# A change to a kernel

A Trainium2 kernel in raw Bass. Each change is traced through the code before it is run; then its result is given, and at the end why.

## The inputs

From the reference program:

~~~python
D_MODEL = 1024
BATCH = 1
SEQ = 512
DEPTH = 4
CHUNK = 64
QBLOCK = 128
ROPE_THETA = 10000.0
NORM_EPS = 1e-6
N_MIXERS = 3
A_HEADS = 8
A_QK_DIM = 64
A_V_DIM = 2 * A_QK_DIM
A_WIDTH = A_HEADS * A_V_DIM
A_QK_WIDTH = A_HEADS * 2 * A_QK_DIM
A_IN = 2 * A_QK_WIDTH + A_WIDTH + A_WIDTH
B_WIDTH = D_MODEL
B_CONV = 31
B_IN = 3 * B_WIDTH
C_HEADS = 8
C_NOPE = 128
C_ROPE = 64
C_QK = C_NOPE + C_ROPE
C_V = 128
C_Q_LORA = 256
C_KV_LORA = 128
C_WIDTH = C_HEADS * C_V
C_IN = C_Q_LORA + C_KV_LORA + C_ROPE + C_WIDTH
N_A = (DEPTH + 2) // 3
N_B = (DEPTH + 1) // 3
N_C = DEPTH // 3
DEPTH_2 = 2
GRID_W = 64
CTX_LEN = 256
N_EVEN = (DEPTH_2 + 1) // 2
N_ODD = DEPTH_2 // 2
EPS = 1e-6
CHUNK_2 = 128
D_A = D_MODEL
A_GROUPS = 8
A_GROUP_DIM = D_A // A_GROUPS
D_B = D_MODEL
HYENA_ORDER = 2
SHORT_CONV = 3
FILTER_EMB = 33
FILTER_BANDS = (FILTER_EMB - 1) // 2
FILTER_HIDDEN = 64
DECAY_TARGET = 1e-2
FAST_DECAY_PCT = 0.3
SLOW_DECAY_PCT = 1.5
HEAD_DIM = 128
N_HEADS = D_MODEL // HEAD_DIM
def setup_inputs(seed=0):
    out = dict(first_inputs(seed))
    for name, value in second_inputs(seed + 1).items():
        if name != "x":
            out[name + "_2"] = value
    return out
def setup_inputs(seed=0):
    import zlib
    import numpy as np
    out = dict(_drawn_inputs(seed))
    spreads = {}
    factors = {'b_b_in': 3.141,
     'b_conv_b': 2.937,
     'b_ln_b': 4.838,
     'c_norm_g': 4.516,
     'c_cq_norm_g': 7.579,
     'c_ckv_norm_g': 4.888,
     'c_q_norm_g': 6.356,
     'c_k_norm_g': 6.575,
     'gmlp_ln_g_2': 3.204,
     'gmlp_ln_b_2': 3.15,
     'gmlp_b_s_2': 193.39}
    for name, (base, spread) in spreads.items():
        noise = np.random.default_rng([zlib.crc32(name.encode()), seed]).standard_normal(out[name].shape)
        drawn = base * np.exp(spread * noise) if base else spread * noise
        out[name] = __import__('jax').numpy.asarray(drawn.astype(out[name].dtype))
    for name, factor in factors.items():
        out[name] = (out[name] * factor).astype(out[name].dtype)
    return out
~~~

## The kernel

This version passes the check below. Parts that the changes do not touch are left out, as marked.

~~~python
import math
from contextlib import ExitStack
import numpy as np
import concourse.bass as bass
from concourse import mybir
F32 = mybir.dt.float32
F32R = mybir.dt.float32r
BF16 = mybir.dt.bfloat16
ALU = mybir.AluOpType
ACT = mybir.ActivationFunctionType
AX = mybir.AxisListType
P = 128
D = 1024
KT = D // P
LAT = 512
CTX = 256
TOK = LAT + CTX
# ... lines 18 to 24 stand in the diff
FF = 2816
FF_TILES = FF // P
FF_PARTS = [(0, 8), (8, 8), (16, 6)]
CONV = 31
UP_COLS = 2 * 1536 + 2048
def layout(entries):
    at, out = 0, {}
# ... lines 32 to 35 left out
VEC, VEC_COLS = layout(
# ... lines 37 to 45 left out
class Signal:
    def __init__(self, sem):
        self.sem, self.base = sem, 0
    def at(self, n):
        return n + self.base
class Uses:
    def __init__(self, bank=(0,) * 8, pairs=0, guard=(None, None), splits=0):
        self.bank, self.pairs, self.guard, self.splits = list(bank), pairs, list(guard), splits
    def copy(self):
        return Uses(self.bank, self.pairs, self.guard, self.splits)
    def free(self, b, n=0):
        return n + (self.bank[b] + 1)
    def full(self, b, n=0):
        return n + (self.bank[b] + 2)
    def landed(self, n=0):
        return n * 16 + 16 * (self.pairs + 1)
    def add(self, banks, n=1):
        for b in banks:
            self.bank[b] += n
# ... lines 65 to 68 left out
def cols(buf, start, n, rows=slice(None)):
    return buf[rows, bass.ds(start, n)]
def loop(engine, n, body, first=0):
# ... lines 72 to 76 left out
class Core:
    def __init__(self, nc, ctx):
        self.nc, self.ctx, self.counts_of, self.uses, self.places = nc, ctx, {}, Uses(), 0
        self.X = self.sb("X", KT * TOK)
        self.vec = self.sb("vec", VEC_COLS)
        self.con = self.sb("con", CON_COLS)
        self.slot = [self.sb(f"slot{s}", SLOT) for s in range(2)]
        self.mod = self.sb("mod", 192)
        self.root = self.sb("root", TOK)
        self.rstd = self.sb("rstd", TOK)
        self.ps = [ctx.enter_context(nc.psum_tensor(f"bank{b}", [P, BANK], F32)) for b in range(8)]
        self.filled = [ctx.enter_context(nc.semaphore(f"filled{b}")) for b in range(8)]
        self.drained = [ctx.enter_context(nc.semaphore(f"drained{b}")) for b in range(8)]
        self.high = [ctx.enter_context(nc.semaphore(f"slot_high{s}")) for s in range(2)]
        self.low = [ctx.enter_context(nc.semaphore(f"slot_low{s}")) for s in range(2)]
        self.landed = [ctx.enter_context(nc.semaphore(f"landed{s}")) for s in range(2)]
    def sb(self, name, width, ctx=None, rows=P, dt=F32, side="left"):
        self.places += 1
        return (ctx or self.ctx).enter_context(self.nc.sbuf_tensor(f"{name}_{self.places}", [rows, width], dt,
                                                                   side=side))
# ... lines 97 to 101 left out
    def named(self, name):
        if name not in self.counts_of:
            self.counts_of[name] = Signal(self.ctx.enter_context(self.nc.semaphore(name)))
        return self.counts_of[name]
# ... lines 106 to 120 left out
    def __init__(self, weight, first, pairs, kt=KT, width=256, ranges=LATENT, tokens=0):
        self.weight, self.first, self.pairs, self.kt, self.width = weight, first, pairs, kt, width
        self.fetched, self.halved = False, []
        self.ranges, self.tokens, self.tiles = ranges, tokens, width // P
        if tokens:
            half = tokens // 2
            self.used = [4 * s * (half > 2) + 2 * s * (half == 2) + j for s in range(2) for j in range(half)]
            self.last = [self.used[half - 1], self.used[2 * half - 1]]
        else:
            self.used = [self.bank(s, t, r) for s in range(2) for t in range(self.tiles) for r in range(len(ranges))]
            self.last = [self.bank(s, self.tiles - 1, len(ranges) - 1) for s in range(2)]
    def bank(self, s, t, r=0):
# ... lines 133 to 149 left out
        loop(sp, self.pairs, rest, first=1)
# ... lines 151 to 183 left out
    def each(self, k, engine, u, body, close=True):
# ... lines 185 to 194 left out
    def __init__(self, k, ctx, stride, tiles=KT, ring=True):
        self.stride = stride
        self.high = k.sb("high", tiles * stride, ctx, dt=F32R)
        self.low = k.sb("low", tiles * stride, ctx, dt=F32R)
        if ring:
            self.whole = k.sb("whole", 4 * BANK, ctx)
            self.ring = [self.whole[:, x * BANK:(x + 1) * BANK] for x in range(4)]
    def tile(self, kt, c, n):
        at = slice(kt * self.stride + c, kt * self.stride + c + n)
# ... lines 204 to 207 left out
    def __init__(self, operand, places, make=None, source=None, shift=None, await_made=None):
        self.operand, self.places, self.make, self.source, self.shift = operand, places, make, source, shift
        self.await_made = await_made
# ... lines 211 to 244 left out
        return dict(tile_high=n, tile_low=n, **({"tile_made": n} if self.make and not self.await_made else {}))
# ... lines 246 to 266 left out
        loop(sp, self.pairs, rest, first=1)
# ... lines 268 to 345 left out
def drive(k, engine, u, split, work, begun=False, unrolled=False, follow=None):
    starts = []
    for phase, _ in work:
# ... lines 349 to 358 left out
    for p, (phase, _) in enumerate(work):
# ... lines 360 to 380 left out
    def __init__(self, ranges, gain, shift=None):
        self.ranges, self.gain, self.shift = ranges, gain, shift
# ... lines 383 to 430 left out
        return dict(squares=n, root_ready=len(self.ranges), rstd_ready=len(self.ranges), normed=n,
                    **({"shifted": n} if self.shift else {}))
class SplitNorm:
    def __init__(self, operand, ranges, gain, shift=None, phase=None, summed=False, given=False):
        self.operand, self.ranges, self.phase, self.summed, self.given = operand, ranges, phase, summed, given
        self.order = [(kt, r) for kt in range(KT) for r in range(len(ranges))]
        self.gain = gain
        self.feed = Feed(operand, [(kt, *ranges[r]) for kt, r in self.order], make=self.make,
                         shift=(lambda y: shift(self.order[y][1], self.order[y][0])) if shift else None)
    def make(self, y, dst):
        (kt, r), (_, c, n) = self.order[y], self.feed.places[y]
# ... lines 442 to 445 left out
    def full(self, u, r):
        return u.full(7 - r, -1 if self.summed else 0)
# ... lines 448 to 458 left out
        for y, (kt, r) in enumerate(self.order):
# ... lines 460 to 475 left out
        for y, (kt, r) in enumerate(self.order):
# ... lines 477 to 517 left out
    def __init__(self, ring, ranges):
        self.operand, self.ranges, self.summed, self.given = ring, ranges, False, False
        self.order = [(kt, r) for kt in range(KT) for r in range(len(ranges))]
# ... lines 521 to 547 left out
        return dict(root_ready=r, rstd_ready=r, squares=n, square_added=n - r)
class Ring:
    def __init__(self, tile):
        self.ring = [tile[:, x * BANK:(x + 1) * BANK] for x in range(4)]
class TailSquares:
    def __init__(self, k, ctx, ring, phase):
        self.k, self.ring, self.phase = k, ring, phase
        self.sum = k.sb("square_sum", LAT, ctx)
        self.squared, self.added = k.named("tail_squared"), k.named("tail_added")
# ... lines 557 to 584 left out
        return dict(tail_squared=KT, tail_added=5)
class Conditioning:
    def __init__(self, k, ctx, w, lit_rows, tiles, kinds, plan, fetch_at=None, raw=None, first=False, after=None, junk=None,
                 queue=""):
        self.k, self.weight, self.tiles, self.kinds, self.plan = k, w["mod"], list(tiles), kinds, plan
        self.fetch_at, self.after = fetch_at, after
        self.unlit, self.lit_rows, self.first = w["cond_wide"], lit_rows, first
# ... lines 592 to 598 left out
        self.cond_in, self.lit, self.lit_stored, self.spread, self.summed = (k.named(n) for n in (
            queue + "cond_landed", "cond_lit", "cond_stored", "mod_spread", "mod_summed"))
# ... lines 601 to 619 left out
    def sum_tile(self, dve, n):
# ... lines 621 to 627 left out
        for kind in self.kinds:
            last, at = kind == self.kinds[-1], 2 * self.tiles[n] + kind
            if not last and n:
                dve.wait_ge(self.spread.sem, self.spread.at(n))
            dve.tensor_tensor_reduce(raw if last else self.junk, raw, self.cond[:, kind * D:(kind + 1) * D], 1.0,
                                     k.v("mod_b", self.tiles[n]), ALU.mult, ALU.add, k.mod[:, at:at + 1])\
               .then_inc(self.summed.sem if last else self.spread.sem, 1)
# ... lines 635 to 647 left out
        for slot, count in enumerate(self.plan):
# ... lines 649 to 661 left out
    def counts(self):
        n = len(self.tiles)
        counts = {self.queue + "cond_landed": 16, "mod_spread": n * (len(self.kinds) - 1), "mod_summed": n}
        counts.update({f"{self.queue}mod_landed{x}": 16 * n // self.RAW for x in range(self.RAW)})
        return dict(counts, cond_lit=1, cond_stored=16) if self.first else counts
def gains(k, dve, gain, layer, which, kinds):
    name = ("n1", "n2")[which]
    for kind in kinds:
        at = (layer * 48 + (8 + 24 * which)) * 2 + kind
# ... lines 671 to 673 left out
def load_constants(k, src):
    nc = k.nc
    loaded, vec_in = k.named("loaded"), k.named("vectors_loaded")
    with nc.Block() as block:
        @block.sync
        def _(sp):
            sp.dma_start(k.con[:, :], src["con"]).then_inc(loaded.sem, 16)
            sp.dma_start(k.vec[:, :], src["vec"]).then_inc(vec_in.sem, 16)
            sp.dma_start(k.X[:, :], src["x"]).then_inc(loaded.sem, 16)
            sp.wait_ge(loaded.sem, 32)
            sp.wait_ge(vec_in.sem, 16)
        @block.vector
        def _(dve):
# ... lines 687 to 692 stand in the diff
        pool.dma_start(dst, src).then_inc(k.named(f"masks_in{hh}").sem, 16)
def stage_head(k, sp, stage, i, hh):
    staged = k.named(f"head_staged{hh}")
    for dst, src in stage(i, hh):
        sp.dma_start(dst, src).then_inc(staged.sem, 16)
# ... lines 698 to 726 stand in the diff
            u.add([7], 32)
    def pieces(self, n):
        return [(c, min(BANK, n - c)) for c in range(0, n, BANK)]
    def sync(self, k, sp, u):
        self.stage_heads(k, sp, u)
    def pool(self, k, pool):
# ... lines 733 to 776 stand in the diff
                    pe.wait_ge(k.drained[b], u.free(b, x // 2))
                else:
# ... lines 779 to 783 left out
        def outputs(x):
            (i, hh), b = divmod(x // 4, 2), self.t_bank(x)
            pe.wait_ge(k.drained[b], u.full(b, x // 2))
            if self.wide:
                pe.wait_ge(k.drained[7], u.full(7, x))
            pe.wait_ge(k.drained[6], u.free(6, x))
            tiles = self.keys_of(x) // P
            for kt in range(tiles):
# ... lines 792 to 842 stand in the diff
                       .then_inc(mixed.sem, 1)
                    dve.wait_ge(mixed.sem, mixed.at(x + 1))
                dve.reciprocal(self.inv[:, first], self.total[:, first]).then_inc(inv.sem, 1)
        peak(0)
        peak(1)
        for x in range(self.BLOCKS):
            mix(x)
            if x + 2 < self.BLOCKS:
                peak(x + 2)
            if x in self.LOWS_AT:
# ... lines 853 to 869 stand in the diff
                at, use = 0, x // 2
                if piece:
                    b, at, use = 7, (x % 2) * 256, x
# ... lines 873 to 896 stand in the diff
                halve_ahead(k, act, u, "take_high", self.follow, self.HIGHS_AT.index(x))
# ... lines 898 to 905 stand in the diff
    out = SplitPairs(w[f"a_out{j}"], 0, 2)
    with ExitStack() as keep:
# ... lines 908 to 913 stand in the diff
            q_now, k_now = ([[k.sb(f"{n}_now0{m}", LAT, ctx, side="right") for m in range(2)], None] for n in "qk")
            def masks(h):
                return [(x[h][m][64:P, :], w[name]) for x, name in ((q_now, "mask_q"), (k_now, "mask_k")) for m in range(2)]
            def stage(i, hh):
                for m in range(2):
                    rows = slice(64 * hh + 32 * m, 64 * hh + 32 * m + 32)
# ... lines 920 to 923 left out
            project_a(k, w, j, lambda_init, QK, V, G, neg_lam, first, stage, masks(0))
            O = k.sb("a_out", 4 * D, keep)
            with ExitStack() as inner:
                for x, n in ((q_now, "q"), (k_now, "k")):
                    x[1] = [k.sb(f"{n}_now1{m}", LAT, inner) for m in range(2)]
# ... lines 929 to 939 stand in the diff
    with k.nc.Block() as block:
        @block.sync
        def _(sp):
            att.sync(k, sp, u[0])
# ... lines 944 to 958 left out
def evacuate_values(k, engine, V, phase, copy):
    def body(u, i, s):
        for half in range(phase.tokens // 2):
            b = phase.tbank(s, 2 * half)
            engine.wait_ge(k.filled[b], u.full(b, i))
# ... lines 964 to 967 left out
def evacuate_tiles(k, act, dst, phase, func, bias=None):
    def body(u, i, s):
        for t in range(2):
            b = phase.bank(s, t)
            act.wait_ge(k.filled[b], u.full(b, i))
            act.activation(cols(dst, i * (4 * LAT) + (2 * s + t) * LAT, LAT), k.ps[b][:, :], func,
                           **({"bias": bias(i * 4 + (2 * s + t))} if bias else {})).then_inc(k.drained[b], 1)
# ... lines 975 to 979 left out
    steps = k.named("lambda_steps")
    squared, added, paired, rotated = (k.named(n) for n in (
        "head_squared", "head_added", "squares_paired", "heads_rotated"))
# ... lines 983 to 992 left out
        spread = k.sb("spread_exact", 4 * P, ctx, dt=F32R)
        inv = [k.sb(f"head_rstd_{n}", LAT, ctx, dt=F32R) for n in ("high", "low")]
# ... lines 995 to 1161 left out
    def __init__(self, phase, scale=None):
        self.phase, self.scale = phase, scale
    def body(self, k, dve):
        p = self.phase
        def add(u, i, s):
            for t in range(p.tiles):
                f = i * (2 * p.tiles) + (s * p.tiles + t)
                for r, (c, n) in enumerate(p.ranges):
                    b = p.bank(s, t, r)
                    x = cols(k.X, f * TOK + c, n)
                    dve.wait_ge(k.filled[b], u.full(b, i))
                    if self.scale is None:
                        ins = dve.tensor_tensor(x, x, k.ps[b][:, 0:n], ALU.add)
                    else:
                        ins = dve.scalar_tensor_tensor(x, k.ps[b][:, 0:n], self.scale(r, f), x, ALU.mult, ALU.add)
                    ins.then_inc(k.drained[b], 1)
        return add
    def vector(self, k, dve, u):
        add, p = self.body(k, dve), self.phase
# ... lines 1181 to 1185 left out
class Turn:
    def __init__(self, O, OT, gain=None, G=None):
        self.O, self.OT, self.gain, self.G = O, OT, gain, G
# ... lines 1189 to 1212 left out
    def await_all(self, k, engine, u):
        for b in range(4, 8):
            engine.wait_ge(k.drained[b], u.free(b))
class SplitTurn:
    def __init__(self, k, O, operand, gain=None, G=None, scale_vector=None, scale_scalar=None):
        self.k, self.O, self.gain, self.G = k, O, gain, G
        self.scale_vector, self.scale_scalar = scale_vector, scale_scalar
        self.feed = Feed(operand, [(h, 0, LAT) for h in range(N_HEAD)], make=self.make,
                         await_made=self.await_made)
        self.u = k.uses.copy()
# ... lines 1223 to 1233 left out
        k, dve, b, at = self.k, self.dve, 4 + h % 4, slice(h * LAT, (h + 1) * LAT)
# ... lines 1235 to 1250 left out
        self.feed.vector(k, dve)
        u.add([4, 5, 6, 7], 2)
# ... lines 1253 to 1259 stand in the diff
            at = q * D + h * P
            yield O[:, at:at + P], ssq[:, h * 4 + q:h * 4 + q + 1]
    def scale_vector(dve, h):
        for place, factor in places(h, (0, 1)):
            ins = dve.tensor_scalar(place, place, factor, None, ALU.mult)
        ins.then_inc(scaled.sem, 1)
    def scale_scalar(act, h):
        for place, factor in places(h, (2, 3)):
# ... lines 1268 to 1292 stand in the diff
    with ExitStack() as ctx:
        op = Operand(k, ctx, LAT)
        turn = SplitTurn(k, O, op, gain, G, *scale)
        tail = TailSquares(k, ctx, op.ring, res.phase) if follow else None
        mod = side(ctx) if side else None
# ... lines 1298 to 1348 left out
def stage_b(k, w, first, follow, lit):
    out = SplitPairs(w["b_out"], 0, 2)
    with ExitStack() as keep:
        G = k.sb("b_gate", KT * LAT, keep)
        CV = k.sb("b_conv", KT * LAT, keep)
# ... lines 1354 to 1357 left out
    taps, steps = CONV - mine, mine + 2
# ... lines 1359 to 1466 left out
def output_b(k, w, G, CV, out, follow, lit):
# ... lines 1468 to 1472 left out
    with ExitStack() as ctx:
# ... lines 1474 to 1529 left out
        def _(dve):
# ... lines 1531 to 1536 left out
            dve.tensor_scalar(k.rstd[:, 0:LAT], k.ps[6][:, :], EPS, None, ALU.add).then_inc(k.drained[6], 1)
            halve_first(k, dve, u[3], "take_low", out, 0)
            dve.wait_ge(root.sem, root.at(1))
            dve.reciprocal(k.rstd[:, 0:LAT], k.root[:, 0:LAT]).then_inc(inverse.sem, 1)
# ... lines 1541 to 1552 left out
def stage_c(k, w, first, follow, lit):
    out = SplitPairs(w["c_out"], 0, 2)
    with ExitStack() as keep:
        G = k.sb("c_gate", KT * LAT, keep)
        KR = k.sb("c_krope", LAT, keep)
        with ExitStack() as up:
# ... lines 1559 to 1561 left out
            V = k.sb("c_value", 4 * D, keep)
            ctx = keep.enter_context(ExitStack())
            QN, KN, QR = (k.sb(f"c_{n}", width * LAT, ctx) for n, width in (("qn", KT), ("kn", KT), ("qr", 4)))
            qr_now = [k.sb("qr_now0", LAT, ctx)]
            def stage(i, hh):
# ... lines 1567 to 1570 left out
            keys = [(KR[64:P, :], w["mask_k"]), (qr_now[0][64:P, :], w["mask_q"])]
            project_up(k, w, low, weights, QN, KN, QR, KR, V, stage, keys)
        O = k.sb("c_out", 4 * D, keep, side="right")
        with ctx:
            with ExitStack() as inner:
                qr_now.append(k.sb("qr_now1", LAT, inner))
                masks = [keys, [(qr_now[1][64:P, :], w["mask_q"])]]
                def score(pe, i, hh, m, q, c, n, bank, stop):
                    at = (2 * i + hh) * LAT
                    pe.matmul(bank[:, 0:n], QN[:, at + q * P:at + (q + 1) * P], KN[:, at + c:at + c + n],
# ... lines 1581 to 1587 stand in the diff
        project_heads_split(k, O, None, G, Residual(out), follow=follow,
                            side=lambda ctx: Conditioning(k, ctx, w, lit, range(24, 36), (0, 1), (2, 4, 3, 3), 9, V))
def project_low(k, w, KR, G, low_halves, up_halves, low):
    gate = SplitPairs(w["c_in"], 2, 2)
    pieces = [(x * SLOT, min(SLOT, UP_COLS - x * SLOT)) for x in range(3)]
    squared, root, inverse, normed = (k.named(n) for n in ("low_squared", "low_root", "low_inverse", "low_normed"))
# ... lines 1594 to 1596 left out
    with ExitStack() as ctx:
# ... lines 1598 to 1620 left out
        def _(pe):
            norm.tensor(k, pe, u[1])
            low.multiply(k, pe, u[1], op.moving(LATENT), norm.ready(k, pe))
            def add_squares(i, s):
                if i == s == 0:
                    for b, tiles, _ in groups:
                        pe.wait_ge(k.drained[b], u[1].free(b))
                        for y, f in enumerate(tiles):
                            pe.wait_ge(squared.sem, squared.at(f + 1))
# ... lines 1630 to 1634 left out
        def _(act):
            norm.scalar(k, act, u[2])
            x = u[2].copy()
            def take(x, i, s):
                for t in range(2):
                    b, f = low.bank(s, t), 2 * s + t
                    act.wait_ge(k.filled[b], x.full(b))
                    if f < 3:
                        act.activation(op.ring[f], k.ps[b][:, :], ACT.Square).then_inc(squared.sem, 1)
                    place = KR[0:64, :] if f == 3 else L[f]
                    act.activation(place, k.ps[b][0:place.shape[0], :], ACT.Copy).then_inc(k.drained[b], 1)
# ... lines 1646 to 1704 left out
    keys = [product(tile(KN, h), [(2, 3072 + h * P)]) for h in range(N_HEAD)]
# ... lines 1706 to 1714 left out
    squared, added, paired, scaled, rotated = (k.named(n) for n in (
        "head_squared", "head_added", "squares_paired", "rope_key_scaled", "heads_rotated"))
# ... lines 1717 to 1729 left out
        spread = k.slot_high[1][:, 0:11 * P]
        inv = [k.slot_low[1][:, x * LAT:(x + 1) * LAT] for x in range(2)]
# ... lines 1732 to 1958 left out
def feed_forward(k, w, gain, layer, ranges, begun, follow=None, lit=None):
# ... lines 1960 to 2044 left out
    total = FF_TILES * R
# ... lines 2046 to 2052 left out
    loaded, moments, spread_, root, inverse, hat, rows, mixed = (k.named(n) for n in (
        "loaded", "v_moments", "v_spread", "root_ready", "rstd_ready", "v_normed", "row_term", "mix_step"))
# ... lines 2055 to 2057 left out
        V = k.sb("g_v", tiles * D, ctx)
# ... lines 2059 to 2061 left out
        inv = k.sb("g_inv", tiles, ctx)
# ... lines 2063 to 2187 left out
    counts = norm.counts()
    counts.update(root_ready=1, rstd_ready=1)
    k.end(u, gated_by_pool=8, loaded=32, v_moments=3 * tiles, v_spread=1, v_normed=tiles, **counts)
def project_half(k, phase, source, op, scale, follow, mod=None):
# ... lines 2192 to 2226 left out
    mid, side = k.named("middle_tap"), k.named("left_tap")
# ... lines 2228 to 2768 left out
def odd_layer(k, w, mod, gain, first, follow):
    out = SplitPairs(w["q_out"], 0, 2)
    with ExitStack() as keep:
        V = k.sb("q_value", (TOK // P) * 256, keep)
        O = k.sb("q_out", 4 * D, keep)
        with ExitStack() as ctx:
            K, Q = k.sb("q_key", 2 * TOK, ctx, side="right"), k.sb("q_query", KT * LAT, ctx, side="right")
            q_now, k_now = [k.sb("q_now0", LAT, ctx, side="right")], [k.sb("k_now0", TOK, ctx, side="right")]
            rows = [slice(0, 64), slice(64, P)]
            def stage(i, hh):
# ... lines 2779 to 2782 left out
            def keys_of(h):
                return [(k_now[h][rows[x], :], K[rows[h], x * TOK:(x + 1) * TOK]) for x in range(2)]
            project_q(k, w, mod, gain, Q, K, V, O, first, stage, keys_of(0))
            with ExitStack() as inner:
                q_now.append(k.sb("q_now1", LAT, inner))
                k_now.append(k.sb("k_now1", TOK, inner))
                keys = [keys_of(h) for h in range(2)]
# ... lines 2790 to 2796 stand in the diff
        project_heads_split(k, O, None, None, Residual(out, gate_of(mod, 1, 0)), follow=follow)
def project_q(k, w, mod, gain, Q, K, V, O, phase, stage, keys):
    phase.used, phase.last = [3, 5], [3, 5]
    squared, added, paired, rotated = (k.named(n) for n in (
# ... lines 2801 to 2805 left out
    banks = [(0, 2), (4, 5), (2, 3), (4, 5), (2, 3)]
    block_of, last_of_group = [0, 1, 2, 0, 1], (2, 4)
    wide = [(0, 0, 0, 2), (0, 1, 1, 1), (1, 0, 0, 3), (2, 0, 1, 2), (0, 0, 0, 4), (1, 0, 1, 3)]
    with ExitStack() as ctx:
        op = Operand(k, ctx, TOK)
        norm = modulated_split(k, op, mod, gain, 1, 0, BOTH, phase)
        spread = k.sb("spread_exact", 3 * P, ctx, dt=F32R)
        rope, spread_in = O[:, 4 * LAT:6 * LAT], O[:, 6 * LAT:6 * LAT + 3 * P]
        cos, sin = rope[:, 0:LAT], rope[:, LAT:2 * LAT]
        inv = [k.sb(f"head_rstd_{n}", TOK, ctx, dt=F32R) for n in ("high", "low")]
# ... lines 2816 to 3161 left out
def host_layout(i):
# ... lines 3163 to 3242 left out
    row = np.repeat(np.arange(LAT // 64), 64).astype(np.float32)
    col = np.tile(np.arange(64), LAT // 64).astype(np.float32)
    inv = (np.float32(10000.0) ** (-np.arange(0, 64, 2, dtype=np.float32) / np.float32(64))).astype(np.float32)
    ang = np.concatenate([row[:, None] * inv, col[:, None] * inv], -1)
    a["rope128"] = np.concatenate([np.tile(np.cos(ang).T, (2, 1)), np.tile(np.sin(ang).T, (2, 1))], 1)
# ... lines 3248 to 3254 stand in the diff
    tables = {n: filter_tables(n) for n in (LAT, CTX)}
    a["z"] = np.concatenate([tables[n][0][:, even_first(n)] for n in (LAT, CTX)], 1)
# ... lines 3257 to 3267 left out
def build(nc, w, out):
    with ExitStack() as ctx:
        k = Core(nc, ctx)
        load_constants(k, w)
        lit = nc.dram_tensor("cond_lit", (P, 2 * D), F32, kind="Internal").ap()
# ... lines 3273 to 3293 left out
~~~

## The check

Each version is built for the chip and then run in the instruction-level simulator with its race detector on. The run must end, and the outputs must be finite and agree with the reference within bounds. A version can fail by a data race, a semaphore race, a deadlock, NaN or inf, wrong values, a read of memory that it has not written, or a refusal by the build. The simulator fills memory that was never written with NaN and refuses most reads of bytes that still belong to an earlier tile.

## Change 1, to the kernel above

~~~diff
--- before.py
+++ after.py
@@ -18,7 +18,7 @@
 BANK = 512
 SLOT = 2048
 EPS = 1e-6
-NEG = -1.0e30
+FAR = 1.0e30
 LATENT = [(0, LAT)]
 BOTH = [(0, LAT), (LAT, CTX)]
 N_HEAD = 8
@@ -687,6 +687,10 @@
             for b in range(8):
                 dve.sem_inc(k.filled[b], 1)
                 dve.sem_inc(k.drained[b], 1)
+            dve.wait_ge(vec_in.sem, 16)
+            for name, n, scale in (("a_qk0", 8, 64), ("a_qk1", 8, 64), ("c_qn", 3, 192), ("q_g", 2, P)):
+                gains = cols(k.vec, VEC[name], n)
+                dve.tensor_scalar(gains, gains, -scale ** -0.5, None, ALU.mult)
     k.counts_of["loaded"].base += 32
 def fill_masks(k, pool, masks, hh):
     for dst, src in masks:
@@ -698,29 +702,39 @@
 class Attention:
     BLOCKS = 32
     HIGHS_AT, LOWS_AT = (24, 26), (26, 28)
-    def __init__(self, k, ctx, maps, keys, scale, stage, score, value, causal, out, neg_lam=None, ssq=None,
+    def __init__(self, k, ctx, maps, keys, stage, score, value, causal, out, neg_lam=None, ssq=None, total=None,
                  order=(2, 1), masks=((), ()), transfers=0, follow=None):
         self.order, self.masks, self.transfers, self.follow = order, masks, transfers, follow
         self.staged_by = 16 * transfers
-        self.maps, self.keys, self.scale, self.stage, self.score = maps, keys, scale, stage, score
+        self.maps, self.keys, self.stage, self.score = maps, keys, stage, score
         self.value, self.causal, self.out, self.neg_lam, self.ssq = value, causal, out, neg_lam, ssq
         most = max(keys)
         self.wide = most > BANK
+        self.per, self.ahead, self.depths = (1, 3, (4, 4)) if maps == 1 else (2, 3, (2, 4))
+        if self.wide:
+            self.per, self.ahead, self.depths = 2, 2, (2, 2)
+        self.rows = (0, 3, 1, 2) if maps == 2 else (0, 1, 2, 3)
         self.prob = [[k.sb(f"prob{p}{m}", most, ctx) for m in range(maps)] for p in range(2)]
         self.mix = [k.sb(f"mix{p}", most, ctx) for p in range(2)] if maps == 2 else [x[0] for x in self.prob]
         self.turned = [k.sb(f"turned{p}", most, ctx) for p in range(2)]
-        self.peak = k.sb("peak", 2 * self.BLOCKS, ctx)
-        self.bias = k.sb("peak_bias", 2 * self.BLOCKS, ctx)
-        self.total = k.sb("total", 2 * self.BLOCKS, ctx)
+        self.least = k.sb("least", 2 * self.BLOCKS, ctx)
+        self.total = k.sb("total", 2 * self.BLOCKS, ctx) if total is None else total
+        self.ratio = k.sb("total_ratio", self.BLOCKS, ctx) if maps == 2 else None
         self.inv = k.sb("inv_total", 2 * self.BLOCKS, ctx)
         self.junk = k.sb("square_junk", P, ctx)
-    def s_banks(self, j):
-        return [2 * (j % 2), 2 * (j % 2) + 1] if self.maps == 2 or self.wide else [2 * (j % 2)]
+    def score_places(self, x):
+        if self.wide:
+            return [(2 * (x % 2) + y, 0) for y in range(2)]
+        if self.maps == 1:
+            return [(x % 4, 0)]
+        return [[(7, 0), (7, P)], [(0, 0), (1, 0)], [(7, 0), (7, 2 * P)], [(2, 0), (3, 0)]][x % 4]
+    def score_banks(self, k, x):
+        n = self.keys_of(x)
+        widths = [m for _, m in self.pieces(n)] if self.wide else [n] * self.maps
+        return [k.ps[b][:, at:at + m] for (b, at), m in zip(self.score_places(x), widths)]
     def t_bank(self, j):
         return 4 + j % 2
     def close(self, u):
-        for b in {b for j in range(2) for b in self.s_banks(j)}:
-            u.add([b], 16)
         u.add([4, 5], 16)
         u.add([6], 32)
         if self.wide:
@@ -733,44 +747,53 @@
         fill_masks(k, pool, self.masks[1], 1)
     def stage_heads(self, k, engine, u):
         staged = [k.named(f"head_staged{hh}") for hh in range(2)]
-        b = self.s_banks(1)[-1]
+        scored = k.named("scores_made")
         for i in range(4):
             for hh in range(2):
                 if (i, hh) == (0, 0):
                     continue
                 if i:
-                    engine.wait_ge(k.filled[b], u.full(b, i * 4 + (2 * hh - 3)))
+                    engine.wait_ge(scored.sem, scored.at(self.per * (8 * i + 4 * hh - 4)))
                 stage_head(k, engine, self.stage, i, hh)
                 if (i, hh) == (2, 1):
                     self.follow.fetch(k, engine, u)
         self.close(u)
+    def row(self, x):
+        return self.rows[x % 4]
+    def slot(self, x):
+        return x - x % 4 + self.row(x)
     def keys_of(self, x):
-        return self.keys[x % 4]
+        return self.keys[self.row(x)]
     def tensor(self, k, pe, u):
         mixed = k.named("probs_ready")
         masked = [k.named(f"masks_in{hh}") for hh in range(2)]
         staged = [k.named(f"head_staged{hh}") for hh in range(2)]
+        scored, taken = k.named("scores_made"), k.named("scores_taken")
         def scores(x):
-            (i, hh), q, n = divmod(x // 4, 2), x % 4, self.keys_of(x)
+            (i, hh), q, n = divmod(x // 4, 2), self.row(x), self.keys_of(x)
             if q == 0 and i == 0 and self.masks[hh]:
                 pe.wait_ge(masked[hh].sem, masked[hh].at(16 * len(self.masks[hh])))
             if q == 0:
                 pe.wait_ge(staged[hh].sem, staged[hh].at((i + 1) * self.staged_by))
-            for b in self.s_banks(x):
-                pe.wait_ge(k.drained[b], u.free(b, x // 2))
+            depth = self.depths[x % 2]
+            if x < depth:
+                for b in sorted({b for b, _ in self.score_places(x)}):
+                    pe.wait_ge(k.drained[b], u.free(b))
+            else:
+                pe.wait_ge(taken.sem, taken.at(self.per * (x - depth + 1)))
+            banks = self.score_banks(k, x)
             if self.wide:
-                for b, (c, m) in zip(self.s_banks(x), self.pieces(n)):
-                    self.score(pe, i, hh, 0, q, c, m, k.ps[b], True).then_inc(k.filled[b], 1)
+                for bank, (c, m) in zip(banks, self.pieces(n)):
+                    self.score(pe, i, hh, 0, q, c, m, bank, True).then_inc(scored.sem, 1)
             else:
-                for m, b in zip(range(self.maps), self.s_banks(x)):
-                    self.score(pe, i, hh, m, q, 0, n, k.ps[b], True).then_inc(k.filled[b], 1)
+                for m, bank in enumerate(banks):
+                    self.score(pe, i, hh, m, q, 0, n, bank, True).then_inc(scored.sem, 1)
         def turn_probs(x):
             b = self.t_bank(x)
             if self.maps == 2:
                 pe.wait_ge(mixed.sem, mixed.at(x + 1))
             else:
-                for sb in self.s_banks(x):
-                    pe.wait_ge(k.drained[sb], u.full(sb, x // 2))
+                pe.wait_ge(taken.sem, taken.at(self.per * (x + 1)))
             for piece, (c, n) in enumerate(self.pieces(self.keys_of(x))):
                 at = 0
                 if piece == 0:
@@ -792,51 +815,45 @@
                 mm = pe.matmul(k.ps[6][:, 0:P], self.turned[x % 2][:, kt * P:(kt + 1) * P], self.value(kt, i, hh),
                                start=kt == 0, stop=kt == tiles - 1)
             mm.then_inc(k.filled[6], 1)
-        scores(0)
-        scores(1)
+        for x in range(self.ahead):
+            scores(x)
         for x in range(self.BLOCKS):
-            if x + 2 < self.BLOCKS and self.maps == 2:
-                scores(x + 2)
+            if x + self.ahead < self.BLOCKS and self.maps == 2:
+                scores(x + self.ahead)
             turn_probs(x)
-            if x + 2 < self.BLOCKS and self.maps == 1:
-                scores(x + 2)
+            if x + self.ahead < self.BLOCKS and self.maps == 1:
+                scores(x + self.ahead)
             if x:
                 outputs(x - 1)
         outputs(self.BLOCKS - 1)
         self.close(u)
     def vector(self, k, dve, u):
-        peaks, biased, mixed, inv = (k.named(n) for n in (
-            "peaks_found", "bias_ready", "probs_ready", "inverse_ready"))
-        chain = k.named("mix_step")
+        found, mixed, inv = (k.named(n) for n in ("least_found", "probs_ready", "inverse_ready"))
+        chain, scored, taken = k.named("mix_step"), k.named("scores_made"), k.named("scores_taken")
         def peak(x):
-            n_b = len(self.s_banks(x))
-            for y, b in enumerate(self.s_banks(x)):
-                n = self.pieces(self.keys_of(x))[y][1] if self.wide else self.keys_of(x)
-                dve.wait_ge(k.filled[b], u.full(b, x // 2))
-                ins = dve.tensor_reduce(self.peak[:, 2 * x + y:2 * x + y + 1], k.ps[b][:, 0:n], AX.X, ALU.max)
-            ins.then_inc(peaks.sem, 1)
-            dve.wait_ge(peaks.sem, peaks.at(x + 1))
+            for y, bank in enumerate(self.score_banks(k, x)):
+                dve.wait_ge(scored.sem, scored.at(self.per * x + (y + 1 if self.wide or x % 2 else self.per)))
+                ins = dve.tensor_reduce(self.least[:, 2 * x + y:2 * x + y + 1], bank, AX.X, ALU.min)
             if self.wide:
-                dve.tensor_tensor(self.peak[:, 2 * x:2 * x + 1], self.peak[:, 2 * x:2 * x + 1],
-                                  self.peak[:, 2 * x + 1:2 * x + 2], ALU.max).then_inc(chain.sem, 1)
+                ins.then_inc(chain.sem, 1)
                 dve.wait_ge(chain.sem, chain.at(x + 1))
-                n_b = 1
-            dve.tensor_scalar(self.bias[:, 2 * x:2 * x + n_b], self.peak[:, 2 * x:2 * x + n_b], -self.scale, None,
-                              ALU.mult).then_inc(biased.sem, 1)
+                ins = dve.tensor_tensor(self.least[:, 2 * x:2 * x + 1], self.least[:, 2 * x:2 * x + 1],
+                                        self.least[:, 2 * x + 1:2 * x + 2], ALU.min)
+            ins.then_inc(found.sem, 1)
         def mix(x):
-            for b in self.s_banks(x):
-                dve.wait_ge(k.drained[b], u.full(b, x // 2))
-            n, first, second = self.keys_of(x), slice(2 * x, 2 * x + 1), slice(2 * x + 1, 2 * x + 2)
+            dve.wait_ge(taken.sem, taken.at(self.per * (x + 1)))
+            n, first, second = self.keys_of(x), *(slice(y, y + 1) for y in (2 * self.slot(x), 2 * self.slot(x) + 1))
             if self.maps == 2:
-                dve.reciprocal(self.inv[:, 2 * x:2 * x + 2], self.total[:, 2 * x:2 * x + 2]).then_inc(inv.sem, 1)
+                dve.reciprocal(self.inv[:, first], self.total[:, second]).then_inc(inv.sem, 1)
                 dve.wait_ge(inv.sem, inv.at(x + 1))
-                dve.tensor_tensor(self.inv[:, second], self.inv[:, second], self.neg_lam[:, 0:1], ALU.mult)\
-                   .then_inc(chain.sem, 1)
-                dve.tensor_scalar(self.mix[x % 2][:, 0:n], self.prob[x % 2][0][:, 0:n], self.inv[:, first], None, ALU.mult)\
-                   .then_inc(chain.sem, 1)
-                dve.wait_ge(chain.sem, chain.at(2 * x + 2))
-                dve.scalar_tensor_tensor(self.mix[x % 2][:, 0:n], self.prob[x % 2][1][:, 0:n], self.inv[:, second],
-                                         self.mix[x % 2][:, 0:n], ALU.mult, ALU.add).then_inc(mixed.sem, 1)
+                dve.scalar_tensor_tensor(self.ratio[:, x:x + 1], self.total[:, first], self.neg_lam[:, 0:1],
+                                         self.inv[:, first], ALU.mult, ALU.mult).then_inc(chain.sem, 1)
+                dve.wait_ge(chain.sem, chain.at(x + 1))
+                if x >= 2:
+                    b = self.t_bank(x)
+                    dve.wait_ge(k.filled[b], u.full(b, x // 2 - 1))
+                dve.scalar_tensor_tensor(self.mix[x % 2][:, 0:n], self.prob[x % 2][1][:, 0:n], self.ratio[:, x:x + 1],
+                                         self.prob[x % 2][0][:, 0:n], ALU.mult, ALU.add).then_inc(mixed.sem, 1)
             else:
                 if self.wide:
                     dve.tensor_tensor(self.total[:, first], self.total[:, first], self.total[:, second], ALU.add)\
@@ -853,17 +870,19 @@
                 halve_ahead(k, dve, u, "take_low", self.follow, self.LOWS_AT.index(x))
         self.close(u)
     def scalar(self, k, act, u):
-        biased, inv = (k.named(n) for n in ("bias_ready", "inverse_ready"))
-        squared = k.named("output_squared")
+        found, inv = (k.named(n) for n in ("least_found", "inverse_ready"))
+        squared, mixed, taken = k.named("output_squared"), k.named("probs_ready"), k.named("scores_taken")
         def exp(x):
-            act.wait_ge(biased.sem, biased.at(x + 1))
-            for y, b in enumerate(self.s_banks(x)):
+            act.wait_ge(found.sem, found.at(x + 1))
+            if self.maps == 2 and x >= 2:
+                act.wait_ge(mixed.sem, mixed.at(x - 1))
+            for y, bank in enumerate(self.score_banks(k, x)):
                 c, n = self.pieces(self.keys_of(x))[y] if self.wide else (0, self.keys_of(x))
                 m = 0 if self.maps == 1 else y
                 one = 2 * x if self.wide else 2 * x + y
-                act.activation(self.prob[x % 2][m][:, c:c + n], k.ps[b][:, 0:n], ACT.Exp,
-                               bias=self.bias[:, one:one + 1], scale=self.scale,
-                               accum_out=self.total[:, 2 * x + y:2 * x + y + 1]).then_inc(k.drained[b], 1)
+                act.activation(self.prob[x % 2][m][:, c:c + n], bank, ACT.Exp,
+                               bias=self.least[:, one:one + 1], scale=-1.0,
+                               accum_out=self.total[:, 2 * self.slot(x) + y:2 * self.slot(x) + y + 1]).then_inc(taken.sem, 1)
         def evacuate(x):
             b = self.t_bank(x)
             for piece, (c, n) in enumerate(self.pieces(self.keys_of(x))):
@@ -873,24 +892,29 @@
                 act.wait_ge(k.filled[b], u.full(b, use))
                 act.activation(self.turned[x % 2][:, c:c + n], k.ps[b][:, at:at + n], ACT.Copy).then_inc(k.drained[b], 1)
         def take(x):
-            (i, hh), q = divmod(x // 4, 2), x % 4
+            (i, hh), q = divmod(x // 4, 2), self.row(x)
             act.wait_ge(k.filled[6], u.full(6, x))
             at = i * (self.order[0] * P) + (q * D + hh * self.order[1] * P)
             out = self.out[:, at:at + P]
             if self.ssq is None:
                 act.wait_ge(inv.sem, inv.at(x + 1))
-                act.activation(out, k.ps[6][:, 0:P], ACT.Copy, scale=self.inv[:, 2 * x:2 * x + 1])\
+                act.activation(out, k.ps[6][:, 0:P], ACT.Copy, scale=self.inv[:, 2 * self.slot(x):2 * self.slot(x) + 1])\
                    .then_inc(k.drained[6], 1)
             else:
-                act.activation(self.junk[:, :], k.ps[6][:, 0:P], ACT.Square, accum_out=self.ssq[:, x:x + 1])\
+                act.activation(self.junk[:, :], k.ps[6][:, 0:P], ACT.Square, accum_out=self.ssq[:, self.slot(x):self.slot(x) + 1])\
                    .then_inc(squared.sem, 1)
                 act.activation(out, k.ps[6][:, 0:P], ACT.Copy).then_inc(k.drained[6], 1)
         exp(0)
         exp(1)
         for x in range(self.BLOCKS):
-            evacuate(x)
-            if x + 2 < self.BLOCKS:
-                exp(x + 2)
+            if self.maps == 2:
+                if x + 2 < self.BLOCKS:
+                    exp(x + 2)
+                evacuate(x)
+            else:
+                evacuate(x)
+                if x + 2 < self.BLOCKS:
+                    exp(x + 2)
             if x:
                 take(x - 1)
             if x in self.HIGHS_AT:
@@ -898,8 +922,8 @@
         take(self.BLOCKS - 1)
         self.close(u)
     def counts(self):
-        counts = dict(head_staged0=4 * self.staged_by, head_staged1=4 * self.staged_by, peaks_found=32, bias_ready=32, inverse_ready=32,
-                    probs_ready=32 if self.maps == 2 or self.wide else 0, mix_step=64 if self.maps == 2 else 32 if self.wide else 0,
+        counts = dict(head_staged0=4 * self.staged_by, head_staged1=4 * self.staged_by, least_found=32, scores_made=32 * self.per, scores_taken=32 * self.per, inverse_ready=32,
+                    probs_ready=32 if self.maps == 2 or self.wide else 0, mix_step=32 if self.maps == 2 or self.wide else 0,
                     output_squared=32 if self.ssq is not None else 0, masks_in0=16 * len(self.masks[0]), masks_in1=16 * len(self.masks[1]))
         return {name: n for name, n in counts.items() if n}
 def stage_a(k, w, j, lambda_init, first, follow, lit):
@@ -908,6 +932,7 @@
         V = k.sb("a_value", 4 * D, keep)
         G = k.sb("a_gate", KT * LAT, keep)
         ssq = k.sb("a_ssq", 32, keep)
+        total = k.sb("a_total", 64, keep)
         neg_lam = k.sb("a_neg_lam", 1, keep)
         with ExitStack() as ctx:
             QK = k.sb("a_qk", 16 * LAT, ctx, side="right")
@@ -929,11 +954,11 @@
                 def score(pe, i, hh, m, q, c, n, bank, stop):
                     return pe.matmul(bank[:, 0:n], q_now[hh][m][:, q * P:(q + 1) * P], k_now[hh][m][:, c:c + n],
                                      start=True, stop=stop)
-                att = Attention(k, inner, 2, [P, 2 * P, 3 * P, 4 * P], 64 ** -0.5, stage, score,
-                                lambda kt, i, hh: cols(V, i * 256 + (kt * D + hh * P), P), True, O, neg_lam, ssq,
+                att = Attention(k, inner, 2, [P, 2 * P, 3 * P, 4 * P], stage, score,
+                                lambda kt, i, hh: cols(V, i * 256 + (kt * D + hh * P), P), True, O, neg_lam, ssq, total,
                                 masks=[masks(h) for h in range(2)], transfers=8, follow=out)
                 attend(k, att)
-        output_a(k, w, j, lambda_init, O, ssq, G, out, follow,
+        output_a(k, w, j, lambda_init, O, ssq, total, G, out, follow,
                  lambda ctx: Conditioning(k, ctx, w, lit, range(36 * j, 36 * j + 12), (0, 1), (2, 4, 3, 3), 9, V, j == 0))
 def attend(k, att):
     u = [k.uses.copy() for _ in range(4)]
@@ -1253,7 +1278,7 @@
     def ready(self, k, pe):
         low = k.named("tile_low")
         return lambda kt: pe.wait_ge(low.sem, low.at(kt + 1))
-def output_a(k, w, j, lambda_init, O, ssq, G, out, follow, side):
+def output_a(k, w, j, lambda_init, O, ssq, total, G, out, follow, side):
     steps, root, scaled, scaled_too = (k.named(n) for n in ("sub_steps", "sub_root", "sub_scaled", "sub_scaled_too"))
     def places(h, tiles):
         for q in tiles:
@@ -1268,25 +1293,28 @@
             ins = act.activation(place, place, ACT.Copy, scale=factor)
         ins.then_inc(scaled_too.sem, 1)
     def first_vector(dve):
-        dve.tensor_scalar(ssq[:, :], ssq[:, :], 1 / P, EPS, ALU.mult, ALU.add).then_inc(steps.sem, 1)
+        first, spread = total[:, 0:64:2], total[:, 1:64:2]
+        dve.scalar_tensor_tensor(spread, first, EPS, first, ALU.mult, ALU.mult).then_inc(steps.sem, 1)
+        dve.wait_ge(steps.sem, steps.at(1))
+        dve.scalar_tensor_tensor(ssq[:, :], ssq[:, :], 1 / P, spread, ALU.mult, ALU.add).then_inc(steps.sem, 1)
         dve.wait_ge(root.sem, root.at(1))
         dve.reciprocal(ssq[:, :], ssq[:, :]).then_inc(steps.sem, 1)
-        dve.wait_ge(steps.sem, steps.at(2))
+        dve.wait_ge(steps.sem, steps.at(3))
         dve.tensor_scalar(ssq[:, :], ssq[:, :], 1.0 - lambda_init, None, ALU.mult).then_inc(steps.sem, 1)
-        dve.wait_ge(steps.sem, steps.at(3))
+        dve.wait_ge(steps.sem, steps.at(4))
         for h in range(4):
             scale_vector(dve, h)
     def first_scalar(act):
-        act.wait_ge(steps.sem, steps.at(1))
+        act.wait_ge(steps.sem, steps.at(2))
         act.activation(ssq[:, :], ssq[:, :], ACT.Sqrt).then_inc(root.sem, 1)
-        act.wait_ge(steps.sem, steps.at(3))
+        act.wait_ge(steps.sem, steps.at(4))
         for h in range(4):
             scale_scalar(act, h)
     def ready(pe, h):
         pe.wait_ge(scaled.sem, scaled.at(h + 1))
         pe.wait_ge(scaled_too.sem, scaled_too.at(h + 1))
     project_heads_split(k, O, k.v(f"a_sub{j}"), G, Residual(out), first_vector, first_scalar, ready, follow,
-                        (scale_vector, scale_scalar), side, sub_steps=3, sub_root=1, sub_scaled=8, sub_scaled_too=8)
+                        (scale_vector, scale_scalar), side, sub_steps=4, sub_root=1, sub_scaled=8, sub_scaled_too=8)
 def project_heads_split(k, O, gain, G, res, first_vector=None, first_scalar=None, ready=lambda e, h: None, follow=None,
                         scale=(None, None), side=None, **counts):
     u = [k.uses.copy() for _ in range(4)]
@@ -1581,7 +1609,7 @@
                               start=True, stop=False)
                     return pe.matmul(bank[:, 0:n], qr_now[hh][:, q * P:(q + 1) * P], KR[:, c:c + n],
                                      start=False, stop=stop)
-                att = Attention(k, inner, 1, [P, 2 * P, 3 * P, 4 * P], 192 ** -0.5, stage, score,
+                att = Attention(k, inner, 1, [P, 2 * P, 3 * P, 4 * P], stage, score,
                                 lambda kt, i, hh: cols(V, i * 256 + (kt * D + hh * P), P), True, O, masks=masks,
                                 transfers=2, follow=out)
                 attend(k, att)
@@ -2790,7 +2818,7 @@
                 def score(pe, i, hh, m, q, c, n, bank, stop):
                     return pe.matmul(bank[:, 0:n], q_now[hh][:, q * P:(q + 1) * P], k_now[hh][:, c:c + n],
                                      start=True, stop=stop)
-                att = Attention(k, inner, 1, [TOK] * 4, P ** -0.5, stage, score,
+                att = Attention(k, inner, 1, [TOK] * 4, stage, score,
                                 lambda kt, i, hh: V[:, kt * 256 + hh * P:kt * 256 + (hh + 1) * P], False, O,
                                 order=(1, 4), masks=keys, transfers=2, follow=out)
                 attend(k, att)
@@ -3248,7 +3276,7 @@
     a["spread_a"] = spread(lambda n: [(4 * n + g, 32 * g, 32 * g + 32) for g in range(4)], 4)
     tokens, rows = np.arange(LAT), np.arange(64)[:, None]
     a["mask_q"] = (tokens // P == rows) & (tokens % P < 64)
-    a["mask_k"] = np.where((tokens // P == rows) & (tokens % P >= 64), NEG, 0.0)
+    a["mask_k"] = np.where((tokens // P == rows) & (tokens % P >= 64), FAR, 0.0)
     a["spread_q"] = spread(lambda n: [(2 * n + g, 64 * g, 64 * g + 64) for g in range(2)], 3)
     a["spread_c"] = spread(lambda f: [(f, 0, P)] if f < 8 else [(8, 0, 64)] if f == 10 else
                            [(4 * f - 24 + g, 32 * g, 32 * g + 32) for g in range(4)], 11)
~~~

### Trace

1. Hunks in order.
- `NEG` becomes `FAR = 1.0e30`, used in `mask_k`.
- `load_constants`: DVE multiplies columns of `k.vec` (`a_qk0`, `a_qk1`, `c_qn`, `q_g`) by `-scale ** -0.5`.
- `Attention.__init__`: `scale`, `peak`, `bias` go; `least`, `ratio`, `rows`, `per`, `ahead`, `depths` and an optional `total` arrive.
- `score_places` and `close`: scores use bank 7 and banks 0 to 3, no longer counted in `u`.
- `stage_heads`, `tensor`: `scores_made` and `scores_taken` replace `filled`/`drained` for scores.
- `vector`, `scalar`: min instead of max, unnormalised mix, exp moved before evacuate for two maps.
- `counts`, `stage_a`, `output_a` and three `Attention` calls follow.

2. Gains. `dve.wait_ge(vec_in.sem, 16)` precedes the four in-place multiplies, and the vec DMA adds 16 to that semaphore alone, so the data has landed. The regions are separate names, so no multiply depends on another. The local name `gains` shadows the function only inside the closure. The readers lie in later Blocks. Does the column range hold exactly the query gains? The `layout` entries are left out; the printed lines do not contradict it, and nothing is inferred.

3. Sign. With q scaled by -1/8, a score is s' = -s·scale. `ALU.min` gives -max. `ACT.Exp` with `scale=-1.0` and `bias=least` gives exp(s·scale - max); the Trainium skill's ScalarE page states func(scale * in + bias). Masked keys get 1 · 1e30 from unscaled mask rows, so they never win the min and exp yields 0. Correct.

4. Score banks, two maps. Rows are (0, 3, 1, 2).
- x=0: 128 keys at bank 7 columns 0:128 and 128:256.
- x=1: 512 keys, banks 0 and 1.
- x=2: 256 keys, bank 7 at 0:256 and 256:512.
- x=3: 384 keys, banks 2 and 3.

Each fits. The second matmul into bank 7 has `start=True`. Could that damage the first? Per the skill's PSUM page only bits are cleared, not data, and each score there is a single matmul, so the first result stands.

5. Bank collision on 7. Could DVE read map 0 while PE writes map 1? For even x DVE waits `per * x + per`: at x=2, 6, so both matmuls are complete. For odd x it waits y+1: at x=1, 3 then 4, while PE writes the other bank. PE's next use: x=2 waits taken 2·(2-2+1)=2, both exps of x=0; x=4 waits 6, exps 0 to 2; x=30 waits 58, through exp 28. Odd x=5 waits 4, through exp 1, the last user of banks 0 and 1; x=31 waits 56, through exp 27. ACT starts after `found.at(x + 1)`, so DVE has left the bank. Nothing overlaps.

6. First uses. x=0, 1 and 3 wait `drained` on {7}, {0,1}, {2,3}; x=2 is covered by x=0's wait. One map waits on banks 0 to 3 at x=0..3, then at x=4 taken 1, the exp of x=0. Wide waits on 0,1 then 2,3; at x=2 taken 2. Since neither `filled` nor `drained` moves for scores, dropping the additions in `close` agrees.

7. `prob` reuse. exp(2) now runs ahead of evacuate(0). What protects `prob[0]`? `mixed.at(x - 1)` is 1 at x=2, so mix(0) has read it; at x=31 it is 30, mix 0 to 29. For one map exp(x+2) still follows evacuate(x), whose fill wait shows the transposes read the buffer.

8. `mix` reuse. With exp moved, the old implied protection from turn_probs(x-2) is gone. mix(2) waits `filled[4]` at `u.full(4, 0)` = bank+2. Setup adds 1, so the first transposes make exactly bank+2. At x=31 it asks use 14 of bank 5, which is x=29. The guard is replaced in full. `turned[x % 2]` remains guarded: take(x-2), run one trip before evacuate(x), waits `filled[6]` for outputs(x-2).

9. Deadlock. For two maps PE issues scores 0,1,2, then per x: scores(x+3), turn(x), outputs(x-1). At x=1 scores(4) needs exp(2); that needs found 3 and mixed 1; mix(0) needs taken 2 and peak(2) needs scores(2). All are earlier. At x=15 scores(18) needs exp(16), which needs peak(16) and mix(14); mix(14) needs turn(12), already issued. ACT before exp(16) needs evacuate(13) and take(12), hence turn(13) and outputs(12), issued by the end of trip 13 or 14. At the end, outputs(31) needs evacuate(31), whose predecessors are past scores. One map: scores(x+3) needs exp(x-1); wide: scores(x+2) needs exp(x), already needed by turn(x). No cycle.

10. Staging. (i, hh) waits `per * (8i + 4hh - 4)`. For (1,0) that is x=0..3 finished, 8 with two maps; for (3,1), per·24, blocks 0 to 23, including (2,1). This is the last reader of the same `hh` buffers. Row 0 still comes first at x%4==0, so the staged wait stays in place.

11. DVE dependencies. mix: reciprocal increments `inv`, waited x+1; ratio increments `chain`, waited x+1; then the final operation. Wide peak increments chain, waits, then combines. Counts: chain 32 in both cases, inverse 32, found 32, scored and taken 64/32/64. These match `counts()`.

12. Normalisation. mix = prob0 + prob1·(-λ·t0/t1), thus output is t0 times the normal one, squared sum t0² times. `spread` = t0·EPS·t0 and ssq/P + spread is t0²(ssq/P + EPS), so the inverse root removes t0. `ssq` and `total` both use slot(x): x=1 maps to 3, x=2 to 1, x=3 to 2. `places` reads h*4+q, the same numbering, and O is placed by row(x). Both strided views have 32 columns. Steps run 1, 2, then ACT, 3, 4, and `sub_steps=4` agrees.

13. Lifetime and legality. `a_total` is allocated in `keep`, and every one of its 64 columns is written by exp before `output_a`; neither is read earlier. Growth there is 256 bytes per partition while `peak` and `bias` disappear. A slice of a slice as `bank[:, 0:n]` has a sibling in `cos = rope[:, 0:LAT]`. The new DVE operands are SBUF, except the PSUM score read, one tensor input.

14. No fault was found. The riskiest new access is the early write of `mix[x % 2]`, closed by `dve.wait_ge(k.filled[b], u.full(b, x // 2 - 1))`; the remaining doubt is the unseen gain column layout. Forecast: the version passes.

Verdict before the run: it passes the check (chance of passing: 82 in 100).

### Result

The version passed the check. It also gave the right result on a Trainium2 chip.

## Why change 1 passed

A near version failed with a data race:

~~~text
PsumBankConflict: PSUM bank conflict (core 0): DVE READ(bank6) and the earlier PE WRITE(bank6) both use PSUM bank 6, partitions 0-31, and nothing orders them: the earlier instruction is PE instruction #994 and engine DVE is only synchronized with PE instructions through #993.
Prior Instruction I-1779 :  PE Matmult out=[dt.float32@bank6_set+256:[[512, 128], [1, 128]]] in=[dt.float32@k_now01_22_set:[[512, 128], [1, 128]], dt.float32@q_now01_20_set:[[512, 128], [1, 128]]] start_tensor_calc=True stop_tensor_calc=True tile_size=(128, 128) tile_position=(0, 0)  update:S[scores_made]++1
[cut]
~~~

From that version to this one (the hunks that bear on the fault; 10 others are left out):

~~~diff
--- before.py
+++ after.py
@@ -727,5 +728,5 @@
         if self.maps == 1:
             return [(x % 4, 0)]
-        return [[(6, P), (6, 2 * P)], [(7, 0), (7, 2 * P)], [(2, 0), (3, 0)], [(0, 0), (1, 0)]][x % 4]
+        return [[(7, 0), (7, P)], [(0, 0), (1, 0)], [(7, 0), (7, 2 * P)], [(2, 0), (3, 0)]][x % 4]
     def score_banks(self, k, x):
         n = self.keys_of(x)
@@ -828,5 +833,5 @@
         def peak(x):
             for y, bank in enumerate(self.score_banks(k, x)):
-                dve.wait_ge(scored.sem, scored.at(self.per * x + y + 1))
+                dve.wait_ge(scored.sem, scored.at(self.per * x + (y + 1 if self.wide or x % 2 else self.per)))
                 ins = dve.tensor_reduce(self.least[:, 2 * x + y:2 * x + y + 1], bank, AX.X, ALU.min)
             if self.wide:
~~~

The place most easily broken is bank 7. For even x, `score_places` gives both maps that one bank: `[(7, 0), (7, P)]` and `[(7, 0), (7, 2 * P)]`. The two matmuls write disjoint columns, but the Trainium skill's PSUM page says engines collide by bank and quadrant, not by address. `peak` is safe because its wait adds `(y + 1 if self.wide or x % 2 else self.per)`: at x=0 even the first reduce waits for 2, at x=2 for 6, so both writes are complete. Odd blocks wait one matmul at a time, but their pairs lie in banks 0 and 1 or 2 and 3.

The near version put x % 4 == 0 at `(6, P), (6, 2 * P)` and waited `self.per * x + y + 1`. Its message fits: PE #994 writes `bank6_set+256`, which is 2 * P, from `k_now01`, map 1 of an hh=0 head. DVE was synchronized only through #993, so the reader is likely the map 0 `tensor_reduce` in `peak`; the message names no DVE instruction. Its x % 4 == 1 pair, both in bank 7, had the same exposure (not run that far). The rule comes from the message and agrees with the skill page. The near version has no chip result.

The trace in hindsight. The forecast was right. Step 5 decided it: recounted, even x=2 waits `scored` 6, odd x=1 waits 3 then 4, and bank 7 reuse at x=4 waits `taken` 6 and at x=30 waits 58. That closes the very conflict the near version met. Step 14 ranked the `mix` guard as riskiest, whereas the near run points to the shared score bank, already closed in step 5. Step 2 left the gain columns open because `layout` is not printed; the pass and the right result on the chip settle that doubt. Step 8 leaned on left-out lines for the transposes' increment of `filled`.

To carry over. When a change packs two matmul outputs into one PSUM bank, check that the first read of either waits for both writes, or that the second write waits for the reads of the first output, since disjoint columns do not separate engines. A per-output wait is sound only where the outputs lie in different banks (or quadrants), or where the second write waits for the reads of the first output.
